# A change to a kernel

A Trainium2 kernel in Tile for eight cores. Each change is traced through the code before it is run; then its result is given, and at the end why.

## The inputs

From the reference program:

~~~python
D_MODEL = 1024
BATCH = 1
SEQ = 1024
DEPTH = 1
NSA_HEADS = 8
NSA_KV_GROUPS = 2
NSA_HEAD_DIM = 64
NSA_REP = NSA_HEADS // NSA_KV_GROUPS
NSA_BRANCHES = 3
CMP_STRIDE = 16
CMP_BLOCK = 2 * CMP_STRIDE
CMP_HIDDEN = 2 * NSA_HEAD_DIM
SLC_BLOCK = 64
SLC_TOPK = 8
WINDOW = 512
Q_BLOCK = 128
RET_HEADS = 4
RET_HEAD_DIM = 128
RET_CHUNK = 128
N_BRANCH = 2
BRANCH_WIDTH = NSA_HEADS * NSA_HEAD_DIM
D_FF = -(-8 * D_MODEL // (3 * 256)) * 256
EPS = 1e-6
NEG_INF = -1e9
FORCE_BONUS = 1e4
Q_W = NSA_HEADS * NSA_HEAD_DIM
KV_W = NSA_BRANCHES * 2 * NSA_KV_GROUPS * NSA_HEAD_DIM
NSA_GATE_W = NSA_HEADS * NSA_BRANCHES
RET_W = 4 * RET_HEADS * RET_HEAD_DIM
MERGE_W = N_BRANCH * D_MODEL
N_IN = Q_W + KV_W + NSA_GATE_W + RET_W + MERGE_W
kernel_name = 'hybrid_nsa_retention_block'
_drawn_inputs = setup_float32
def setup_float32(seed: int = 0) -> dict:
    key = jax.random.key(0)
    ks = jax.random.split(key, 16)
    f32 = jnp.float32
    def nrm(k, shape, scale):
        return jax.random.normal(k, shape, f32) * scale
    def gain(k, shape):
        return 1.0 + 0.01 * jax.random.normal(k, shape, f32)
    L, dh = DEPTH, NSA_HEAD_DIM
    return {
        'x': jax.random.normal(ks[0], (BATCH, SEQ, D_MODEL), f32),
        'norm1_g': gain(ks[1], (L, D_MODEL)),
        'w_in': nrm(ks[2], (L, D_MODEL, N_IN), D_MODEL ** -0.5),
        'nsa_q_norm': gain(ks[3], (L, dh)),
        'nsa_k_norm': gain(ks[4], (L, NSA_BRANCHES, dh)),
        'cmp_pe': nrm(ks[5], (L, 2, CMP_BLOCK, dh), 0.1),
        'cmp_w1': nrm(ks[6], (L, 2, CMP_BLOCK, dh, CMP_HIDDEN), (CMP_BLOCK * dh) ** -0.5),
        'cmp_w2': nrm(ks[7], (L, 2, CMP_HIDDEN, dh), CMP_HIDDEN ** -0.5),
        'ret_gn_g': gain(ks[8], (L, RET_HEADS, RET_HEAD_DIM)),
        'w_branch': nrm(ks[9], (L, N_BRANCH, BRANCH_WIDTH, D_MODEL), BRANCH_WIDTH ** -0.5),
        'w_out': nrm(ks[10], (L, D_MODEL, D_MODEL), D_MODEL ** -0.5),
        'norm2_g': gain(ks[11], (L, D_MODEL)),
        'ffn_w_gate': nrm(ks[12], (L, D_MODEL, D_FF), D_MODEL ** -0.5),
        'ffn_w_up': nrm(ks[13], (L, D_MODEL, D_FF), D_MODEL ** -0.5),
        'ffn_w_down': nrm(ks[14], (L, D_FF, D_MODEL), D_FF ** -0.5),
    }
def setup_float32(seed=0):
    import zlib
    import numpy as np
    out = dict(_drawn_inputs(seed))
    spreads = {}
    factors = {'norm1_g': 6.837,
     'nsa_q_norm': 8.0,
     'nsa_k_norm': 8.0,
     'cmp_pe': 3.299,
     'ret_gn_g': 8.0,
     'norm2_g': 8.0}
    for name, (base, spread) in spreads.items():
        noise = np.random.default_rng([zlib.crc32(name.encode()), seed]).standard_normal(out[name].shape)
        drawn = base * np.exp(spread * noise) if base else spread * noise
        out[name] = jnp.asarray(drawn.astype(out[name].dtype))
    for name, factor in factors.items():
        out[name] = (out[name] * factor).astype(out[name].dtype)
    return out
def setup_inputs():
    return {k: jnp.asarray(v).astype(jnp.bfloat16) for k, v in setup_float32(0).items()}
~~~

## The kernel

This version passes the check below. Parts that the changes do not touch are left out, as marked.

~~~python
import numpy as np
import ml_dtypes
import concourse.bass as bass
from concourse import mybir
BF = mybir.dt.bfloat16
F32 = mybir.dt.float32
AF = mybir.ActivationFunctionType
OP = mybir.AluOpType
AX = mybir.AxisListType
NEG = -1e9
EPS = 1e-6
def input_shard_spec():
    return {"x": (None, ("core_a", "core_b", "hbm"), None)}
def _tables():
    bf = ml_dtypes.bfloat16
    p = np.arange(128)
    h2, i = p // 64, p % 64
    cf, cb, qa = [], [], []
    for pid in range(8):
        g, j, r = pid // 4, pid % 4, pid // 2
        gam = 1.0 - 2.0 ** (-5.0 - r)
        F = [np.stack([np.full(128, gam ** 128.0), (h2 == 0) * 1.0, (h2 == 1) * 1.0], 1)]
        B = []
        s = np.arange(4)
        n = np.arange(63)
# ... lines 26 to 32 stand in the diff
        bon = np.where(jb > cur, NEG, np.where(forced, 1e4, 0.0))
# ... lines 34 to 39 stand in the diff
        diag = np.where(kk[None, :] <= q[:, None], 0.0, NEG)
        lo = np.where(kk[None, :] > q[:, None], 0.0, NEG)
        B += [diag, lo]
        for m in (diag, lo):
            mt = m.T.reshape(2, 128, 128)
            B.append(mt.transpose(1, 0, 2)[:, :, 0:64].reshape(128, 128))
        B.append(np.broadcast_to(gam ** (p + 1.0), (128, 128)))
        A = np.zeros((128, 4, 2, 32))
        for hp in range(2):
            A[:, :, hp, 0] = A[:, :, hp, 1] = (2.0 ** -(4.0 * g + 2 * h2 + hp + 1))[:, None]
        B.append(A[:, 0].reshape(128, 64))
        cb.append(np.concatenate(B, 1))
        qa.append(A.transpose(3, 1, 2, 0).reshape(32, 1024))
# ... lines 53 to 56 left out
    ce = 16 * np.arange(64) + 31
    ka[0, 1024:], ka[1, 1024:] = 128 * (ce // 128), ce % 128
# ... lines 59 to 64 left out
    cp = np.concatenate([np.eye(128), ov], 1)
    return (np.stack(cf).astype(np.float32), np.stack(cb).astype(bf), np.stack(qa).astype(bf), ka.astype(bf), cp.astype(bf), kd.astype(np.float32))
def kernel(tc, ins, outs):
    from contextlib import ExitStack
    nc = tc.nc
    V, S, G, T = nc.vector, nc.scalar, nc.gpsimd, nc.tensor
# ... lines 71 to 78 left out
    cpd = nc.inline_tensor(cp_np, name="cpd")
    kdd = nc.inline_tensor(kd_np, name="kdd")
    NP = cp_np.shape[1]
    NF, NB = cf_np.shape[2], cb_np.shape[2]
    groups = [list(range(8))]
    win = ins["w_in"][0].rearrange("(k p) n -> p k n", p=128)
    es = ExitStack()
    with es:
        cst = es.enter_context(tc.sbuf_pool(name="cst", bufs=1, side="left"))
        per = es.enter_context(tc.sbuf_pool(name="per", bufs=1, side="right", reuse_waits="tile"))
        ps = es.enter_context(tc.psum_pool(name="ps", bufs=1))
        S.preload_act_table_set("natural_log_exp_and_others")
# ... lines 91 to 98 stand in the diff
        def wdma(out, in_):
            n = out.shape[1] // 2
            for h in range(2):
                sdma(out[:, h * n:(h + 1) * n], in_[:, h * n:(h + 1) * n])
        rings = [(per, "w8", 9)]
        def w8(shape):
            p_, tag, n = rings[-1]
            return p_.tile(shape, BF, name=tag, tag=tag, bufs=n)
        def bank(tag="S"):
            return ps.tile([128, 512], F32, name=tag, tag=tag, bufs=2)
        def bankb(tag="tr"):
            return ps.tile([128, 1024], BF, name=tag, tag=tag, bufs=1)
        def bank1(tag="acc"):
            return ps.tile([128, 512], F32, name=tag, tag=tag, bufs=1)
        rab = cst.tile([128, 8, 32], F32, name="rab")
        rq = cst.tile([128, 8, 256], BF, name="rq")
        KT = [cst.tile([96, 1024], BF, name=f"KT{b}") for b in range(2)]
        vaug = cst.tile([128, 8, 194], BF, name="vaug")
        rret = cst.tile([128, 8, 512], BF, name="rret")
        rr = cst.tile([128, 8, 128], BF, name="rr")
        ry = cst.tile([128, 8, 128], BF, name="ry")
        KTr = [KT[b][0:64, :].rearrange("p (r f) -> p r f", r=8) for b in range(2)]
        es2 = ExitStack()
        cc = es2.enter_context(tc.collective(replica_groups=groups, shared_outs=[rab[:], rq[:], KTr[0], KTr[1], vaug[:], rret[:], rr[:], ry[:]], sems=7))
# ... lines 123 to 126 left out
        at_ = attp.__enter__()
        early = tc.sbuf_pool(name="early", bufs=1, side="right")
        ep = early.__enter__()
        g1B = ep.tile([128, 1024], BF, name="g1B")
        sdma(g1B[:], ins["norm1_g"][0].partition_broadcast(128))
        cbp = cst.tile([128, NP], BF, name="cbp")
        ld(out=cbp[:], in_=cpd[:, :])
        def wcols(c0, n):
            t_ = w8([128, 8, n])
            if n > 256:
                wdma(t_[:], win[:, :, c0:c0 + n])
            else:
                sdma(t_[:], win[:, :, c0:c0 + n])
            return t_
# ... lines 141 to 143 left out
        ld(out=gq[:, 0:1], in_=ins["nsa_q_norm"][0].rearrange("(d o) -> d o", o=1))
        ld(out=gq[:, 1:4], in_=ins["nsa_k_norm"][0].rearrange("b d -> d b"))
        wzg = ep.tile([128, 8, 24], BF, name="wzg")
        ld(out=wzg[:], in_=win[:, :, 1280:1304])
        wc = wcols(512, 256)
        pe = ep.tile([32, 2, 64], BF, name="pe")
        ld(out=pe[:], in_=ins["cmp_pe"][0].rearrange("v l d -> l v d"))
        w1 = w8([128, 32, 128])
        for kv in range(2):
            for lh in range(2):
                sdma(w1[kv * 64:(kv + 1) * 64, lh * 16:(lh + 1) * 16], ins["cmp_w1"][0, kv].rearrange("l d f -> d l f")[:, lh * 16:(lh + 1) * 16])
        QT = [at_.tile([96, 4, 2, 2, 64], BF, name=f"QT{b}") for b in range(2)]
        KC = at_.tile([96, 64], BF, name="KC")
        for b in (1, 0):
            ld(out=KT[b][64:96, :], in_=kad[:, 0:1024])
        ld(out=KC[64:96, :], in_=kad[:, 1024:1088])
        ld(out=QT[1][64:96].rearrange("p a b c d -> p (a b c d)"), in_=qad[ds(pid, 1), :, :].rearrange("o p c -> p (o c)"))
        cb = at_.tile([128, NB], BF, name="cb")
        sdma(cb[:], cbd[ds(pid, 1), :, :].rearrange("o p c -> p (o c)"))
        w2 = at_.tile([128, 2, 64], BF, name="w2")
        ld(out=w2[:], in_=ins["cmp_w2"][0].rearrange("v f d -> f v d"))
        kdec = cst.tile([128, 4], F32, name="kdec")
# ... lines 166 to 209 stand in the diff
        eps = cst.tile([128, 1], F32, name="eps")
        V.memset(eps[:], EPS)
        oned = cst.tile([128, 128], BF, name="oned")
        V.memset(oned[:], 1.0 / 128)
        qm = ep.tile([128, 8, 256], BF, name="qm")
        vmt = ep.tile([128, 8, 194], BF, name="vm")
        vm = vmt[:, :, 0:130].rearrange("p s (b d) -> p s b d", b=2)
        G.memset(vmt[:], 1.0)
        rm = ep.tile([128, 8, 4, 128], BF, name="rm")
        G.memset(rm[:, :, 2:4, :], 0.0)
        def rs_(t_):
            S.activation(t_, t_, AF.Ln, bias=eps[0:t_.shape[0], :])
            S.activation(t_, t_, AF.Exp, scale=-0.5)
        es.enter_context(tc.manual_schedule(engines={mybir.EngineType.PE, mybir.EngineType.Activation, mybir.EngineType.DVE, mybir.EngineType.Pool}))
        ss = cst.tile([128, 1], F32, name="ss")
        h = ep.tile([128, 1024], BF, name="h")
        S.activation(h[:], x_t[:], AF.Square, scale=1.0 / 32, accum_out=ss[:])
        rs_(ss[:])
        hT = cst.tile([128, 8, 128], BF, name="hT")
        tp = bankb()
        for n in range(2):
            hs = slice(n * 512, (n + 1) * 512)
            V.scalar_tensor_tensor(h[:, hs], x_t[:, hs], ss[:], g1B[:, hs], OP.mult, OP.mult)
        for k in range(8):
            T.transpose(tp[:, k * 128:(k + 1) * 128], h[:, k * 128:(k + 1) * 128], ident)
        for n in range(2):
            V.tensor_copy(hT[:, n * 4:n * 4 + 4].rearrange("p a b -> p (a b)"), tp[:, n * 512:(n + 1) * 512])
        def rowproj(w, n, tag="Z"):
            pt = bank(tag)
            for k in range(8):
                T.matmul(pt[:, 0:n], lhsT=hT[:, k], rhs=w[:, k, 0:n], start=(k == 0), stop=(k == 7))
            return pt
        def colproj(pt, w, c):
            for k in range(8):
                T.matmul(pt[:, c * 128:(c + 1) * 128], lhsT=w[:, k, c * 128:(c + 1) * 128], rhs=hT[:, k], start=(k == 0), stop=(k == 7))
# ... lines 245 to 250 stand in the diff
        qsm = ep.tile([128, 8], F32, name="qsm")
        qh = ep.tile([128, 8, 64], BF, name="qh")
        S.activation(qsq[:], pqv, AF.Square, scale=0.125)
        V.tensor_reduce(qsm[:], qsq[:], AX.X, OP.add)
        rs_(qsm[:])
        pkvb = rowproj(wkv, 512)
        for n in range(2):
            V.tensor_tensor(qh[:, n * 4:n * 4 + 4], pqv[:, n * 4:n * 4 + 4], qsm[:, n * 4:n * 4 + 4].unsqueeze(2).to_broadcast([128, 4, 64]), OP.mult)
        pkv = pkvb[:].rearrange("p (b v g d) -> p b v g d", b=2, v=2, g=2)
        kh = ep.tile([128, 2, 2, 64], BF, name="kh")
        ksq = ep.tile([128, 2, 2, 64], F32, name="ksq")
        ksm = ep.tile([128, 2, 2], F32, name="ksm")
# ... lines 263 to 295 stand in the diff
                    V.tensor_scalar(km[:, b, gg * 4:(gg + 1) * 4, :], src, kg[:, b + 1:b + 2], None, OP.mult)
        nk = 0
# ... lines 298 to 331 stand in the diff
                    c = part * 16
                    T.matmul(pts[kv][:, c:c + 16], lhsT=w1[kv * 64:(kv + 1) * 64, part * 16 + l, :], rhs=kvp[kv * 64:(kv + 1) * 64, part, :, l], start=(l == 0), stop=(l == 15))
        hab = ep.tile([128, 8, 4, 8], F32, name="hab")
# ... lines 335 to 343 stand in the diff
                pt = bank("Z")
                for c in range(4):
                    colproj(pt, wr[n], c)
                src = pt[:].rearrange("p (r c) -> p r c", r=4)
                for hf in range(2):
                    if n == 0:
                        S.copy(rmv[:, :, hf, 0, :], src)
                    else:
                        S.mul(rmv[:, :, hf, 1, :], src, 128.0 ** -0.5)
            else:
                pt = rowproj(wr[2], 512)
                src = pt[:].rearrange("p (r h c) -> p r h c", r=4, h=2)
                for hf in range(2):
                    cs_ = slice(hf * 64, (hf + 1) * 64)
                    S.copy(rmv[:, :, hf, 2, cs_], src[:, :, hf, :])
                for hf in range(2):
                    cs_ = slice(hf * 64, (hf + 1) * 64)
                    V.tensor_tensor(rmv[:, :, hf, 3, cs_], src[:, :, hf, :], kdec[:].unsqueeze(2).to_broadcast([128, 4, 64]), OP.mult)
                inc = cc.remote_dma_broadcast_einops(rret[:], rm[:].rearrange("p s a c -> p s (a c)"), remote_sem=cc.sems[4], rearrange=a2a)
# ... lines 363 to 388 stand in the diff
        gav = vaug[:].rearrange("p (s b) f -> p s b f", b=2)[:, :, ds((pid // 2) % 2, 1), :]
        def gates():
            sgD = at_.tile([128, 4, 2, 64], BF, name="sgD")
            V.tensor_copy(sgD[64:76], gav[64:76, :, :, 130:194].to_broadcast([12, 4, 2, 64]))
            tg = bankb()
            for s in range(4):
                T.transpose(tg[:, s * 12:(s + 1) * 12], sgD[64:76, s].rearrange("p a i -> p (a i)"), ident[64:76, 64:76])
# ... lines 396 to 414 stand in the diff
            hv = hid0[:].rearrange("p (v a) n -> p v a n", a=2)
            V.tensor_tensor(hid[:], hv[:, :, 0, 0:63], hv[:, :, 1, 1:64], OP.add)
            ge = at_.tile([128, 2, 63], F32, name="ge")
            V.tensor_tensor(ge[:], hid[:], hid[:], OP.mult)
# ... lines 419 to 484 stand in the diff
                for hp in range(2):
                    a = s * 2 + hp
                    T.matmul(pOc[:, a * 64:(a + 1) * 64], lhsT=PTc[0:63, s, hp], rhs=VC[0:63, :], start=True, stop=True)
            yc_ = at_.tile([128, 4, 2, 64], F32, name="yc_")
            V.tensor_tensor(yc_[:], pOc[:].rearrange("p (s h d) -> p s h d", s=4, h=2), gt[:, :, :, 0:1].to_broadcast([128, 4, 2, 64]), OP.mult)
            G.tensor_tensor(ya[:], ya[:], yc_[:], OP.add)
        def aug_write(b, s0, s1):
            tA = bankb()
            for s in range(s0, s1):
                for hp in range(2):
                    c = (s * 2 + hp) * 128
                    T.transpose(tA[64:96, c:c + 128], A[:, b, s, hp, :], ident)
            S.copy(QT[b][64:96, s0:s1].rearrange("p a b c d -> p (a b c d)"), tA[64:96, s0 * 256:s1 * 256])
        yT = cst.tile([128, 8, 128], BF, name="yT")
# ... lines 499 to 503 left out
        def max_group(b, s, m):
            kq = kgroups(b, s)[m]
            K = 83 if b == 0 else 67
            pt = bank("S")
# ... lines 508 to 513 left out
        def att_aug(b, s):
            V.tensor_reduce(A[:, b, s, :, 2], pm[:, b, s, :, 0:len(kgroups(b, s))], AX.X, OP.max, negate=True)
            aug_write(b, s, s + 1)
        PTs = {}
        def exp_group(b, s, m):
# ... lines 519 to 522 left out
            pt = bank("T")
# ... lines 524 to 529 left out
        def att_pv(b, s):
            kgs = kgroups(b, s)
            PT = PTs[b, s]
            po = bank1()
            for hp in range(2):
                for m, kq in enumerate(kgs):
                    for kt in range(2):
                        T.matmul(po[:, hp * 65:(hp + 1) * 65], lhsT=PT[:, m, kt, hp * 128:(hp + 1) * 128], rhs=vaug[:, kq * 2 + kt, b * 65:(b + 1) * 65],
                                 start=(m == 0 and kt == 0), stop=(m == len(kgs) - 1 and kt == 1))
            pov = po[:, 0:130].rearrange("p (h d) -> p h d", h=2)
            cd = at_.tile([128, 2], F32, name="cd", tag="cd", bufs=2)
            V.reciprocal(cd[:], pov[:, :, 64])
            V.tensor_tensor(cd[:], cd[:], gt[:, s, :, b + 1], OP.mult)
            if b == 1:
                V.tensor_tensor(ya[:, s], pov[:, :, 0:64], cd[:].unsqueeze(2).to_broadcast([128, 2, 64]), OP.mult)
            else:
                for hp in range(2):
                    V.scalar_tensor_tensor(ya[:, s, hp], pov[:, hp, 0:64], cd[:, hp:hp + 1], ya[:, s, hp], OP.mult, OP.add)
        def zipped(a, b):
            na, nb = (len(kgroups(*a)) if a else 0), (len(kgroups(*b)) if b else 0)
            for m in range(max(na, nb)):
                if m < na:
                    max_group(*a, m)
                if m < nb:
                    exp_group(*b, m)
        def att_fin(s):
            yb = at_.tile([128, 128], BF, name="yb", tag="yb", bufs=2)
            V.tensor_copy(yb[:], ya[:, s].rearrange("p h d -> p (h d)"))
            ty = bankb()
            T.transpose(ty[:, 0:128], yb[:], ident)
            V.tensor_copy(yT[:, 2 * s:2 * s + 2, :], ty[:, 0:128].unsqueeze(1).to_broadcast([128, 2, 128]))
        rv4 = rret[:].rearrange("p r (a c) -> p r a c", a=4)
        oT = cst.tile([128, 8, 128], BF, name="oT")
        st = at_.tile([128, 8, 128], F32, name="st")
        stb = at_.tile([128, 8, 128], BF, name="stb")
# ... lines 565 to 585 stand in the diff
            pt = bank("Z")
            for c in range(4):
                T.matmul(pt[:, c * 128:(c + 1) * 128], lhsT=rv4[:, n * 4 + c, 1, :], rhs=rv4[:, n * 4 + c, 0, :], start=True, stop=True)
            at = at_.tile([128, 4, 128], BF, name="at", tag="at", bufs=2)
            V.tensor_tensor(at[:], pt[:].rearrange("p (c i) -> p c i", c=4), DT.unsqueeze(1).to_broadcast([128, 4, 128]), OP.mult)
            ret_at.append(at)
        def ret4(n):
            po = bank("Z")
            for c in range(4):
                ch = n * 4 + c
                if ch > 0:
                    T.matmul(po[:, c * 128:(c + 1) * 128], lhsT=stb[:, ch], rhs=qdT[:, ch], start=True, stop=False)
                T.matmul(po[:, c * 128:(c + 1) * 128], lhsT=rv4[:, ch, 2, :], rhs=ret_at[n][:, c], start=(ch == 0), stop=True)
            S.copy(oT[:, n * 4:(n + 1) * 4].rearrange("p a b -> p (a b)"), po[:])
            if n == 1:
                inc = cc.remote_dma_broadcast_einops(rr[:], oT[:], remote_sem=cc.sems[5], rearrange=a2a)
                cc.wait_inc(cc.sems[5], inc, acquire=[rr[:]])
        yr = cst.tile([128, 4, 128], BF, name="yr")
        yrf = yr[:].rearrange("p a b -> p (a b)")
        yc = cst.tile([128, 512], F32, name="yc")
        yR = cst.tile([128, 4, 128], BF, name="yR")
        def gn1():
            rv = rr[:].rearrange("p (r h) f -> p r h f", h=2)
            V.tensor_tensor(yr[:], rv[:, :, 0], rv[:, :, 1], OP.add)
            pmu = bank("Z")
            T.matmul(pmu[:], lhsT=oned[:], rhs=yrf, start=True, stop=True)
            V.tensor_tensor(yc[:], yrf, pmu[:], OP.subtract)
        def gn2():
            ysq = at_.tile([128, 512], BF, name="ysq")
            S.activation(ysq[:], yc[:], AF.Square)
            pv = bank("Z")
            T.matmul(pv[:], lhsT=oned[:], rhs=ysq[:], start=True, stop=True)
            yrs = at_.tile([128, 512], F32, name="yrs")
            S.activation(yrs[:], pv[:], AF.Ln, bias=eps[:])
            S.activation(yrs[:], yrs[:], AF.Exp, scale=-0.5)
            V.tensor_tensor(yc[:], yc[:], yrs[:], OP.mult)
            V.tensor_tensor(yR[:].rearrange("p a b -> p (a b)"), yc[:], sgr[:].rearrange("p a b -> p (a b)"), OP.mult)
        def free_early():
            early.__exit__(None, None, None)
            er = es.enter_context(tc.sbuf_pool(name="er", bufs=1, side="right", reuse_waits="tile"))
            rings.append((er, "w8b", 3))
# ... lines 627 to 691 stand in the diff
        fdn = []
        def load_dn(b):
            t_ = w8([128, 4, 1024]) if b < 5 else lp.tile([128, 2, 1024], BF, name="fd5")
            wdma(t_[:, 0:len_(b)], ffd[2][:, b * 4:b * 4 + len_(b), :])
            fdn.append(t_)
        for b in range(2):
            load_dn(b)
        rings.append(rings[0])
        for n in range(6 + 3, 12):
            load_gu(n)
        rings.pop()
        load_dn(2)
        load_dn(3)
        rings.append(rings[0])
        load_dn(4)
        rings.pop()
        load_dn(5)
        mx = lp.tile([128, 8, 128], BF, name="mx")
        def branch(br, n):
            u = bank("S" if br else "T")
# ... lines 712 to 728 left out
        for n in range(2):
            pt = bank("Z")
# ... lines 731 to 752 left out
        for b in range(6):
            nch = len_(b)
            W = nch * 128
# ... lines 756 to 765 left out
        every = [per.tile([128, 8, 512], BF, name="w8", tag="w8", bufs=9) for n in range(2)]
# ... lines 767 to 781 left out
~~~

## The check

Each version is built for the chip and then run in the instruction-level simulator with its race detector on. The run must end, and the outputs must be finite and agree with the reference within bounds. A version can fail by a data race, a semaphore race, a deadlock, NaN or inf, wrong values, a read of memory that it has not written, or a refusal by the build. The simulator fills memory that was never written with NaN and refuses most reads of bytes that still belong to an earlier tile. Tile gives a tile its slot at its first write; tiles of one tag take their slots in the order in which the code first writes them, while other ready work may be reordered; a deadlock over slots is found when the kernel is built. The race detector takes semaphore waits and drains, with what follows from them, as order. Queue order serves between TensorE's matmuls and transposes, except in the row-tile case below; on another engine it does not order a compute instruction's write after an earlier compute instruction's read, whatever the distance. It also counts as data races, when nothing orders them, two engines on one PSUM bank and 32-partition quadrant, reads included; two matmuls from different row tiles of one tiling mode into one bank and quadrant; and two Pool instructions in which different Q7 cores both read or both write the same 16 partitions, the cores being counted from each operand's start partition. A wait on an engine's compute instruction covers its earlier compute instructions. Most reads of SBUF or PSUM bytes last written under another tensor's name are refused, padding included.

## Change 1, to the kernel above

~~~diff
--- before.py
+++ after.py
@@ -26,7 +26,6 @@
         t = 256 * s[None, :] + 64 * j + i[:, None]
         ok = ((16 * n[None, None, :] + 31) <= t[:, :, None]).reshape(128, 252)
         B.append(np.where(ok, 0.0, NEG))
-        B.append(ok * 1.0)
         jb = np.arange(16)[None, None, :]
         cur = (4 * s + j)[None, :, None]
         forced = (jb == 0) | (jb == cur) | (jb == cur - 1)
@@ -34,6 +33,8 @@
         F.append(np.broadcast_to(bon, (128, 4, 16)).reshape(128, 64))
         rel = p[None, :] - p[:, None]
         F.append(np.where(rel >= 0, gam ** np.maximum(rel, 0.0), 0.0))
+        F.append(ok.reshape(128, 4, 63).any(2) * 1.0)
+        F.append((i[:, None] == i[None, :]) * 1.0)
         cf.append(np.concatenate(F, 1))
         kk = np.arange(256)
         q = 64 * j + i
@@ -91,8 +92,11 @@
         ld = nc.sync.dma_start
         stream = []
         Sync = mybir.DependencyInfo(mybir.DependencyClass.Sync, mybir.DependencyReason.DATA)
+        gate = []
         def sdma(out, in_):
             ins_ = ld(out=out, in_=in_)
+            if gate:
+                tc.add_manual_dep(ins_.ins, gate.pop().ins.name, Sync, reason="send first")
             if len(stream) >= 3:
                 tc.add_manual_dep(ins_.ins, stream[-3].ins.name, Sync, reason="pace")
             stream.append(ins_)
@@ -166,44 +170,18 @@
         ld(out=kdec[:], in_=kdd[:, :])
         cf = at_.tile([128, NF], F32, name="cf")
         ld(out=cf[:], in_=cfd[ds(pid, 1), :, :].rearrange("o p c -> p (o c)"))
-        wr = [wcols(1304 + n * 512, 512) for n in range(3)]
         gn = cst.tile([128, 4], BF, name="gn")
         ld(out=gn[:], in_=ins["ret_gn_g"][0].rearrange("r e -> e r"))
-        zw = [wcols(2840 + n * 512, 512) for n in range(5)]
-        wbr = []
-        for n in (1, 0):
-            t_ = w8([128, 4, 1024])
-            wdma(t_[:], ins["w_branch"][0, n].rearrange("(k p) d -> p k d", p=128))
-            wbr.insert(0, t_)
-        wo = []
-        for n in range(2):
-            t_ = w8([128, 4, 1024])
-            wdma(t_[:], ins["w_out"][0].rearrange("(k p) d -> p k d", p=128)[:, n * 4:(n + 1) * 4, :])
-            wo.append(t_)
-        g2B = cst.tile([128, 1024], BF, name="g2B")
-        ld(out=g2B[:], in_=ins["norm2_g"][0].partition_broadcast(128))
-        ffd = [ins["ffn_w_gate"][0].rearrange("(k p) n -> p k n", p=128), ins["ffn_w_up"][0].rearrange("(k p) n -> p k n", p=128),
-               ins["ffn_w_down"][0].rearrange("(k p) n -> p k n", p=128)]
-        def len_(b):
-            return 4 if b < 5 else 2
-        fgu = []
-        def load_gu(n):
-            b, i = n // 2, n % 2
-            W = len_(b) * 128
-            t_ = w8([128, 8, 512])
-            wdma(t_[:, :, 0:W], ffd[i][:, :, b * 512:b * 512 + W])
-            fgu.append(t_)
-        for n in range(6):
-            load_gu(n)
         gC, hm0, hm1 = (cf[:, c:c + 1] for c in range(3))
         bonus = cf[:, 3:67].rearrange("p (s j) -> p s j", s=4)
         DT = cf[:, 67:195]
         cmask = cb[:, 0:252].rearrange("p (s n) -> p s n", s=4)
-        cval = cb[:, 252:504].rearrange("p (s n) -> p s n", s=4)
-        mrow = [cb[:, 504:760], cb[:, 760:1016]]
-        mT = [cb[:, 1016 + m * 128:1144 + m * 128].rearrange("p (k i) -> p k i", k=2) for m in range(2)]
-        qdB = cb[:, 1272:1400]
-        Ainit = cb[:, 1400:1464]
+        mrow = [cb[:, 252:508], cb[:, 508:764]]
+        mT = [cb[:, 764 + m * 128:892 + m * 128].rearrange("p (k i) -> p k i", k=2) for m in range(2)]
+        qdB = cb[:, 1020:1148]
+        Ainit = cb[:, 1148:1212]
+        rowok = cf[:, 195:199]
+        fold = cf[:, 199:327]
         ident = cbp[:, 0:128]
         one = cst.tile([128, 1], F32, name="one")
         V.memset(one[:], 1.0)
@@ -245,6 +223,7 @@
         kg = cst.tile([64, 3], F32, name="kg")
         V.tensor_scalar(kg[:], gq[:, 1:4], 0.125, None, OP.mult)
         V.tensor_tensor(kg[:], kg[:], gq[:, 0:1].to_broadcast([64, 3]), OP.mult)
+        wr = [wcols(1304, 512)]
         pq = rowproj(wq, 512)
         qsq = ep.tile([128, 8, 64], F32, name="qsq")
         pqv = pq[:].rearrange("p (h d) -> p h d", d=64)
@@ -263,33 +242,34 @@
         S.activation(ksq[:], pkv[:, :, 0], AF.Square, scale=0.125)
         V.tensor_reduce(ksm[:], ksq[:], AX.X, OP.add)
         rs_(ksm[:])
-        tq = bankb()
+        tqs = [bank(t_)[:].bitcast(BF) for t_ in ("S", "S")]
         for gg in range(2):
             for hp in range(2):
                 for h2 in range(2):
-                    c = gg * 4 + hp * 2 + h2
-                    T.transpose(tq[0:64, c * 128:(c + 1) * 128], qh[:, gg * 4 + h2 * 2 + hp, :], ident)
+                    c = hp * 2 + h2
+                    T.transpose(tqs[gg][0:64, c * 128:(c + 1) * 128], qh[:, gg * 4 + h2 * 2 + hp, :], ident)
         qmv = qm[:].rearrange("p (g a b) (h i) -> p g a b h i", g=2, a=2, h=4)
-        tqv = tq[:].rearrange("p (g h b i) -> p g h b i", g=2, h=4, b=2)
-        for gg in range(2):
-            for jl in range(2):
-                (V.tensor_copy if gg else S.copy)(qmv[0:64, gg, :, jl], tqv[0:64, gg, :, jl, :].unsqueeze(1).to_broadcast([64, 2, 4, 64]))
+        for jl in range(2):
+            for gg in (1, 0):
+                src = tqs[gg][0:64, 0:512].rearrange("p (h b i) -> p h b i", h=4, b=2)
+                (V.tensor_copy if gg else S.copy)(qmv[0:64, gg, :, jl], src[:, :, jl, :].unsqueeze(1).to_broadcast([64, 2, 4, 64]))
         n2 = cc.remote_dma_broadcast_einops(rq[0:64], qm[0:64], remote_sem=cc.sems[0], rearrange=a2a)
         cc.wait_inc(cc.sems[0], n2, acquire=[rq[0:64]])
+        pc_ = bank("Z")
+        for gg in range(2):
+            for kv in range(2):
+                for k in range(8):
+                    T.matmul(pc_[kv * 64:(kv + 1) * 64, gg * 128:(gg + 1) * 128], lhsT=wc[:, k, kv * 128 + gg * 64:kv * 128 + gg * 64 + 64], rhs=hT[:, k], start=(k == 0), stop=(k == 7))
         V.tensor_tensor(kh[:], pkv[:, :, 0], ksm[:].unsqueeze(3).to_broadcast([128, 2, 2, 64]), OP.mult)
+        tks = [bank("T")[:].bitcast(BF) for b in range(2)]
+        for gg in range(2):
+            for b in (1, 0):
+                T.transpose(tks[b][0:64, gg * 128:(gg + 1) * 128], kh[:, b, gg, :], ident)
         pzg = rowproj(wzg, 24, "S")
-        tk = bank("T")[:].bitcast(BF)
-        for b in (1, 0):
-            for gg in range(2):
-                c = (b * 2 + gg) * 128
-                T.transpose(tk[0:64, c:c + 128], kh[:, b, gg, :], ident)
-        sg = ep.tile([128, 24], F32, name="sg")
-        V.tensor_scalar(sg[:], pzg[:, 0:24], -1.0, 80.0, OP.mult, OP.min)
-        S.activation(sg[:], sg[:], AF.Exp)
         km = ep.tile([64, 2, 8, 128], BF, name="km")
         for gg in range(2):
             for b in (1, 0):
-                src = tk[0:64, (b * 2 + gg) * 128:(b * 2 + gg + 1) * 128].unsqueeze(1).to_broadcast([64, 4, 128])
+                src = tks[b][0:64, gg * 128:(gg + 1) * 128].unsqueeze(1).to_broadcast([64, 4, 128])
                 if b:
                     S.activation(km[:, b, gg * 4:(gg + 1) * 4, :], src, AF.Copy, scale=kg[:, b + 1:b + 2])
                 else:
@@ -298,34 +278,32 @@
         for b in (1, 0):
             nk += cc.remote_dma_broadcast_einops(KTr[b], km[:, b], remote_sem=cc.sems[1], rearrange=a2a)
         cc.wait_inc(cc.sems[1], nk, acquire=[KTr[0], KTr[1]])
+        sg = ep.tile([128, 24], F32, name="sg")
+        V.tensor_scalar(sg[:], pzg[:, 0:24], -1.0, 80.0, OP.mult, OP.min)
+        S.activation(sg[:], sg[:], AF.Exp)
+        tpe = bankb()
+        for kv in range(2):
+            T.transpose(tpe[kv * 64:(kv + 1) * 64, 0:32], pe[:, kv, :], ident[0:32, 0:32])
+        peT = ep.tile([128, 32], F32, name="peT")
+        V.tensor_copy(peT[:], tpe[:, 0:32])
         V.tensor_scalar(sg[:], sg[:], 1.0, None, OP.add)
         sgb = ep.tile([128, 24], BF, name="sgb")
         with nc.allow_low_precision("gates"):
             V.reciprocal(sgb[:], sg[:])
+        tg = bankb()
+        for gg in range(2):
+            T.transpose(tg[64:76, gg * 128:(gg + 1) * 128], sgb[:, gg * 12:(gg + 1) * 12], ident)
+        kvp = ep.tile([128, 2, 16, 16], BF, name="kvp")
+        for part in range(2):
+            V.tensor_tensor(kvp[:, part], pc_[:, 0:256].rearrange("p (c l) -> p c l", l=16), peT[:, part * 16:(part + 1) * 16].unsqueeze(1).to_broadcast([128, 16, 16]), OP.add)
         for gg in range(2):
             S.copy(vm[:, gg * 4:(gg + 1) * 4, :, 0:64], pkv[:, :, 1, gg, :].unsqueeze(1).to_broadcast([128, 4, 2, 64]))
-        tg = bank("T")[:].bitcast(BF)
-        for gg in range(2):
-            T.transpose(tg[64:76, gg * 128:(gg + 1) * 128], sgb[:, gg * 12:(gg + 1) * 12], ident)
         vmv = vmt[:].rearrange("p (g a b) f -> p g a b f", g=2, a=2)
         for gg in range(2):
             V.tensor_copy(vmv[64:76, gg, :, :, 130:194], tg[64:76, gg * 128:gg * 128 + 128].rearrange("p (b i) -> p b i", b=2).unsqueeze(1).to_broadcast([12, 2, 2, 64]))
         nv = cc.remote_dma_broadcast_einops(vaug[:], vmt[:], remote_sem=cc.sems[2], rearrange=a2a)
         cc.wait_inc(cc.sems[2], nv, acquire=[vaug[:]])
-        pt = bank("Z")
-        for gg in range(2):
-            for kv in range(2):
-                for k in range(8):
-                    T.matmul(pt[kv * 64:(kv + 1) * 64, gg * 128:(gg + 1) * 128], lhsT=wc[:, k, kv * 128 + gg * 64:kv * 128 + gg * 64 + 64], rhs=hT[:, k], start=(k == 0), stop=(k == 7))
-        tpe = bankb()
-        for kv in range(2):
-            T.transpose(tpe[kv * 64:(kv + 1) * 64, 0:32], pe[:, kv, :], ident[0:32, 0:32])
-        peT = ep.tile([128, 32], F32, name="peT")
-        V.tensor_copy(peT[:], tpe[:, 0:32])
-        kvp = ep.tile([128, 2, 16, 16], BF, name="kvp")
-        for part in range(2):
-            V.tensor_tensor(kvp[:, part], pt[:, 0:256].rearrange("p (c l) -> p c l", l=16), peT[:, part * 16:(part + 1) * 16].unsqueeze(1).to_broadcast([128, 16, 16]), OP.add)
-        pts = [bank("S"), bank("S")]
+        pts = [bank("T"), bank("S")]
         for kv in range(2):
             for part in range(2):
                 for l in range(16):
@@ -335,9 +313,37 @@
         for kv in range(2):
             pv_ = pts[kv][:, 0:32].rearrange("p (a g c) -> p a g c", a=2, g=2)
             for gg in range(2):
-                V.tensor_copy(hab[:, gg * 4:(gg + 1) * 4, kv * 2:kv * 2 + 2], pv_[:, :, gg, :].unsqueeze(1).to_broadcast([128, 4, 2, 8]))
+                S.copy(hab[:, gg * 4:(gg + 1) * 4, kv * 2:kv * 2 + 2], pv_[:, :, gg, :].unsqueeze(1).to_broadcast([128, 4, 2, 8]))
         n1 = cc.remote_dma_broadcast_einops(rab[:], hab[:].rearrange("p s a c -> p s (a c)"), remote_sem=cc.sems[3], rearrange=a2a)
         cc.wait_inc(cc.sems[3], n1, acquire=[rab[:]])
+        gate.append(cc.last_trigger)
+        wr += [wcols(1304 + n * 512, 512) for n in (1, 2)]
+        zw = [wcols(2840 + n * 512, 512) for n in range(5)]
+        wbr = []
+        for n in (1, 0):
+            t_ = w8([128, 4, 1024])
+            wdma(t_[:], ins["w_branch"][0, n].rearrange("(k p) d -> p k d", p=128))
+            wbr.insert(0, t_)
+        wo = []
+        for n in range(2):
+            t_ = w8([128, 4, 1024])
+            wdma(t_[:], ins["w_out"][0].rearrange("(k p) d -> p k d", p=128)[:, n * 4:(n + 1) * 4, :])
+            wo.append(t_)
+        g2B = cst.tile([128, 1024], BF, name="g2B")
+        ld(out=g2B[:], in_=ins["norm2_g"][0].partition_broadcast(128))
+        ffd = [ins["ffn_w_gate"][0].rearrange("(k p) n -> p k n", p=128), ins["ffn_w_up"][0].rearrange("(k p) n -> p k n", p=128),
+               ins["ffn_w_down"][0].rearrange("(k p) n -> p k n", p=128)]
+        def len_(b):
+            return 4 if b < 5 else 2
+        fgu = []
+        def load_gu(n):
+            b, i = n // 2, n % 2
+            W = len_(b) * 128
+            t_ = w8([128, 8, 512])
+            wdma(t_[:, :, 0:W], ffd[i][:, :, b * 512:b * 512 + W])
+            fgu.append(t_)
+        for n in range(6):
+            load_gu(n)
         rmv = rm[:].rearrange("p (r h) a c -> p r h a c", h=2)
         def ret_proj(n):
             if n < 2:
@@ -363,26 +369,29 @@
                 cc.wait_inc(cc.sems[4], inc, acquire=[rret[:]])
         gz = cst.tile([128, 16, 128], BF, name="gz")
         sgr = cst.tile([128, 4, 128], F32, name="sgr")
-        def zm_proj(n):
+        zcs = {}
+        def zm_a(n):
             pt = bank("Z")
             for c in range(4):
                 colproj(pt, zw[n], c)
-            zc = at_.tile([128, 512], F32, name="zc", tag="zc", bufs=1)
+            zcs[n] = zc = at_.tile([128, 512], F32, name="zc", tag="zc", bufs=2)
             V.tensor_scalar(zc[:], pt[:], -43.0, None, OP.max)
-            ze = at_.tile([128, 512], F32, name="ze", tag="ze", bufs=2)
+        def zm_b(n):
+            zc = zcs[n]
+            ze = at_.tile([128, 512], F32, name="ze", tag="ze", bufs=1)
             S.activation(ze[:], zc[:], AF.Exp, scale=-1.0)
             S.activation(ze[:], ze[:], AF.Ln, bias=one[:])
             if n == 0:
                 S.activation(ze[:], ze[:], AF.Exp, scale=-1.0)
-                V.tensor_tensor(ze[:], zc[:], ze[:], OP.mult)
-                V.tensor_tensor(sgr[:], ze[:].rearrange("p (r c) -> p r c", r=4), gn[:].unsqueeze(2).to_broadcast([128, 4, 128]), OP.mult)
+                G.tensor_tensor(ze[:], zc[:], ze[:], OP.mult)
+                G.tensor_tensor(sgr[:], ze[:].rearrange("p (r c) -> p r c", r=4), gn[:].unsqueeze(2).to_broadcast([128, 4, 128]), OP.mult)
             else:
                 S.activation(gz[:, (n - 1) * 4:n * 4].rearrange("p a b -> p (a b)"), ze[:], AF.Exp, scale=-1.0)
         A = at_.tile([128, 2, 4, 2, 32], BF, name="A")
         gt = at_.tile([128, 4, 2, 3], F32, name="gt")
         gtv = gt[:].rearrange("p s a b -> p s (a b)")
         rqv = rq[:].rearrange("p (s b) f -> p s b f", b=2)[:, :, ds((pid // 2) % 2, 1), :]
-        for b in (1, 0):
+        def qt_copy(b):
             V.tensor_copy(QT[b][0:64].rearrange("p s a b i -> p s (a b i)"), rqv[0:64].rearrange("p s o f -> p s (o f)"))
         for b in (1, 0):
             V.tensor_copy(A[:, b].rearrange("p s h c -> p s (h c)"), Ainit.unsqueeze(1).to_broadcast([128, 4, 64]))
@@ -396,19 +405,16 @@
             sgv = tg[:, 0:48].rearrange("p (s h c) -> p s h c", s=4, h=2)
             V.tensor_scalar(gtv, sgv[:, :, 0, :], hm0, None, OP.mult)
             V.scalar_tensor_tensor(gtv, sgv[:, :, 1, :], hm1, gtv, OP.mult, OP.add)
-        ovf_t = cst.tile([64, 16], F32, name="ovf_t")
-        V.tensor_copy(ovf_t[0:63, :], cbp[0:63, 128:144])
-        ovf = ovf_t[0:63, :]
+        ovb = cbp[0:63, 128:144]
         ya = at_.tile([128, 4, 2, 64], F32, name="ya")
         VC = at_.tile([64, 64], BF, name="VC")
         cm = at_.tile([128, 8], F32, name="cm")
         ce = at_.tile([128, 504], F32, name="ce")
-        ce4 = ce[:].rearrange("p (s h n) -> p s h n", s=4, h=2)
         cev = ce[:].rearrange("p (a n) -> p a n", a=8)
         PTc = at_.tile([64, 4, 2, 2, 64], BF, name="PTc")
-        psm = at_.tile([64, 4, 64], F32, name="psm")
         imp = at_.tile([128, 4, 16], F32, name="imp")
-        def cmp1():
+        cs_ = {}
+        def cmp1a():
             hid0 = at_.tile([128, 4, 64], F32, name="hid0")
             V.tensor_copy(hid0[:].rearrange("p a (r c) -> p a r c", r=8), rab[:].rearrange("p r (a c) -> p a r c", a=4))
             hid = at_.tile([128, 2, 63], F32, name="hid")
@@ -419,66 +425,78 @@
             V.tensor_scalar(ge[:], ge[:], 0.044715, 1.0, OP.mult, OP.add)
             V.tensor_tensor(ge[:], ge[:], hid[:], OP.mult)
             V.tensor_scalar(ge[:], ge[:], -2.0 * 0.7978845608028654, 43.0, OP.mult, OP.min)
+            cs_["hid"], cs_["ge"] = hid, ge
+        def cmp1b():
+            ge = cs_["ge"]
             S.activation(ge[:], ge[:], AF.Exp)
             S.activation(ge[:], ge[:], AF.Ln, bias=one[:])
             S.activation(ge[:], ge[:], AF.Exp, scale=-1.0)
+        def cmp1c():
             hg = at_.tile([128, 2, 63], BF, name="hg")
-            V.tensor_tensor(hg[:], hid[:], ge[:], OP.mult)
-            return hg
-        def cmp2(hg):
-            pc = bank("T")
+            V.tensor_tensor(hg[:], cs_["hid"][:], cs_["ge"][:], OP.mult)
+            pc = bank1()
             for kv in range(2):
                 T.matmul(pc[0:63, kv * 64:(kv + 1) * 64], lhsT=hg[:, kv, :], rhs=w2[:, kv, :], start=True, stop=True)
+            cs_["pc"] = pc
+        def cmp2a():
+            pc = cs_["pc"]
             kcs = at_.tile([64, 1], F32, name="kcs")
             kcj = at_.tile([64, 64], F32, name="kcj")
             S.activation(kcj[0:63, :], pc[0:63, 0:64], AF.Square, scale=0.125, accum_out=kcs[0:63, :])
             rs_(kcs[0:63, :])
             kch = at_.tile([64, 64], BF, name="kch")
             V.tensor_scalar(kch[0:63, :], pc[0:63, 0:64], kcs[0:63, :], None, OP.mult)
-            S.copy(VC[0:63, :], pc[0:63, 64:128])
-            return kch
-        def cmp3(kch):
+            V.tensor_copy(VC[0:63, :], pc[0:63, 64:128])
+            cs_["kch"] = kch
+        def cmp3():
             tkc = bankb()
-            T.transpose(tkc[0:64, 0:63], kch[0:63, :], ident[0:63, 0:63])
+            T.transpose(tkc[0:64, 0:63], cs_["kch"][0:63, :], ident[0:63, 0:63])
             V.tensor_scalar(KC[0:64, 0:63], tkc[0:64, 0:63], kg[:, 0:1], None, OP.mult)
-        def cmp4():
+        def cmp4a():
             pS = bank("T")
             for s in range(4):
                 for hp in range(2):
                     c = (s * 2 + hp) * 63
-                    T.matmul(pS[:, c:c + 63], lhsT=QT[1][0:66, s, hp], rhs=KC[0:66, 0:63], start=True, stop=True)
-            V.tensor_tensor(ce4, pS[:, 0:504].rearrange("p (s h n) -> p s h n", s=4, h=2), cmask.unsqueeze(2).to_broadcast([128, 4, 2, 63]), OP.add)
-            V.tensor_reduce(cm[:], cev, AX.X, OP.max)
-            V.tensor_tensor(cev, cev, cm[:].unsqueeze(2).to_broadcast([128, 8, 63]), OP.subtract)
+                    T.matmul(pS[:, c:c + 63], lhsT=QT[1][0:66, s, hp], rhs=KC[0:66, 0:63], start=True, stop=False)
+                    T.matmul(pS[:, c:c + 63], lhsT=ident, rhs=cmask[:, s], start=False, stop=True)
+            pSv = pS[:, 0:504].rearrange("p (a n) -> p a n", a=8)
+            V.tensor_reduce(cm[:], pSv, AX.X, OP.max)
+            V.tensor_tensor(cev, pSv, cm[:].unsqueeze(2).to_broadcast([128, 8, 63]), OP.subtract)
+        def cmp4b():
             S.activation(ce[:], ce[:], AF.Exp)
+        def cmp4c():
             V.tensor_reduce(cm[:], cev, AX.X, OP.add)
             V.reciprocal(cm[:], cm[:])
-            V.tensor_tensor(ce4, ce4, cval.unsqueeze(2).to_broadcast([128, 4, 2, 63]), OP.mult)
+            V.tensor_tensor(cm[:].rearrange("p (s h) -> p s h", s=4), cm[:].rearrange("p (s h) -> p s h", s=4), rowok.unsqueeze(2).to_broadcast([128, 4, 2]), OP.mult)
             cp = at_.tile([128, 8, 64], BF, name="cp")
             V.tensor_tensor(cp[:, :, 0:63], cev, cm[:].unsqueeze(2).to_broadcast([128, 8, 63]), OP.mult)
-            return cp
-        def cmp5(cp):
-            tP = bankb()
-            for a in range(8):
-                T.transpose(tP[0:63, a * 128:(a + 1) * 128], cp[:, a, 0:63], ident)
-            V.tensor_reduce(psm[0:63], tP[0:63, :].rearrange("p (s h i) -> p s i h", s=4, h=4), AX.X, OP.add)
-            S.copy(PTc[0:63].rearrange("p a b c d -> p (a b c d)"), tP[0:63, :])
-            psd = at_.tile([64, 4, 2, 64], F32, name="psd")
-            V.tensor_copy(psd[0:63], psm[0:63].unsqueeze(2).to_broadcast([63, 4, 2, 64]))
-            return psd
-        def cmp6(psd):
-            pI = bank("T")
+            cs_["cp"] = cp
+        def cmp5():
+            tPs = [bankb(), bank("Z")[:].bitcast(BF)]
+            for n in range(2):
+                for a in range(4):
+                    T.transpose(tPs[n][0:63, a * 128:(a + 1) * 128], cs_["cp"][:, n * 4 + a, 0:63], ident)
+            for n in range(2):
+                (S.copy if n else V.tensor_copy)(PTc[0:63, 2 * n:2 * n + 2].rearrange("p a b c d -> p (a b c d)"), tPs[n][0:63, 0:512])
+        def cmp6a():
+            pI = bank("Z")
             for s in range(4):
-                T.matmul(pI[:, s * 16:(s + 1) * 16], lhsT=psd[0:63, s].rearrange("p a i -> p (a i)"), rhs=ovf, start=True, stop=True)
-            V.tensor_tensor(imp[:], pI[:, 0:64].rearrange("p (s j) -> p s j", s=4), bonus, OP.add)
+                for hp in range(2):
+                    T.matmul(pI[:, s * 16:(s + 1) * 16], lhsT=PTc[0:63, s, hp], rhs=ovb, start=(hp == 0), stop=(hp == 1))
+            i1 = at_.tile([128, 64], F32, name="i1")
+            V.tensor_copy(i1[:], pI[:, 0:64])
+            cs_["pI"] = pI
+            T.matmul(pI[:, 64:128], lhsT=fold, rhs=i1[:], start=True, stop=True)
+        def cmp6b():
+            V.tensor_tensor(imp[:], cs_["pI"][:, 64:128].rearrange("p (s j) -> p s j", s=4), bonus, OP.add)
             t8 = at_.tile([128, 4, 8], F32, name="t8")
             irep = at_.tile([128, 4, 16], F32, name="irep")
             for s in range(4):
                 V.max(out=t8[:, s], in_=imp[:, s])
+            for s in range(4):
                 V.match_replace(out=irep[:, s], in_to_replace=t8[:, s], in_values=imp[:, s], imm_value=-3e38)
             V.tensor_tensor(imp[:], imp[:], irep[:], OP.is_equal)
-            for hp in range(2):
-                V.tensor_scalar(A[:, 0, :, hp, 3:19], imp[:], NEG, None, OP.mult)
+            V.tensor_scalar(A[:, 0, :, :, 3:19], imp[:].unsqueeze(2).to_broadcast([128, 4, 2, 16]), NEG, None, OP.mult)
         def cmp7():
             pOc = bank("T")
             for s in range(4):
@@ -565,21 +583,25 @@
         qdT = at_.tile([128, 8, 128], BF, name="qdT")
         kr = at_.tile([128, 8, 128], BF, name="kr")
         def ret1():
-            V.tensor_tensor(qdT[:], rv4[:, :, 0, :], qdB.unsqueeze(1).to_broadcast([128, 8, 128]), OP.mult)
+            G.tensor_tensor(qdT[:], rv4[:, :, 0, :], qdB.unsqueeze(1).to_broadcast([128, 8, 128]), OP.mult)
             tk = bankb()
             for c in range(8):
                 T.transpose(tk[:, c * 128:(c + 1) * 128], rv4[:, c, 1, :], ident)
             S.copy(kr[:].rearrange("p a b -> p (a b)"), tk[:])
-        def ret2():
+        rst = []
+        def ret2a():
+            for n in range(2):
+                pt = bank("Z")
+                rst.append(pt)
+                for c in range(n * 4, min(n * 4 + 4, 7)):
+                    T.matmul(pt[:, (c % 4) * 128:(c % 4 + 1) * 128], lhsT=kr[:, c], rhs=rv4[:, c, 3, :], start=True, stop=True)
+        def ret2b():
             for c in range(7):
-                if c % 4 == 0:
-                    pt = bank("Z")
-                cc_ = slice((c % 4) * 128, (c % 4 + 1) * 128)
-                T.matmul(pt[:, cc_], lhsT=kr[:, c], rhs=rv4[:, c, 3, :], start=True, stop=True)
+                src = rst[c // 4][:, (c % 4) * 128:(c % 4 + 1) * 128]
                 if c == 0:
-                    V.tensor_copy(st[:, 1], pt[:, cc_])
+                    V.tensor_copy(st[:, 1], src)
                 else:
-                    V.scalar_tensor_tensor(st[:, c + 1], st[:, c], gC, pt[:, cc_], OP.mult, OP.add)
+                    V.scalar_tensor_tensor(st[:, c + 1], st[:, c], gC, src, OP.mult, OP.add)
             G.tensor_copy(stb[:, 1:8], st[:, 1:8])
         ret_at = []
         def ret3(n):
@@ -627,65 +649,104 @@
             for n in range(6, 9):
                 load_gu(n)
         w, c = 1, 0
-        zipped((w, 0), None)
-        zipped((w, 1), None)
-        att_aug(w, 0)
+        M, E, P, Au, F = max_group, exp_group, att_pv, att_aug, att_fin
+        V.tensor_copy(A[:, 1].rearrange("p s h c -> p s (h c)"), Ainit.unsqueeze(1).to_broadcast([128, 4, 64]))
+        qt_copy(1)
+        M(w, 0, 0)
+        M(w, 1, 0)
+        M(w, 1, 1)
+        Au(w, 0)
         gates()
-        zipped((w, 2), (w, 0))
-        att_aug(w, 1)
-        hg = cmp1()
+        M(w, 2, 0)
+        cmp1a()
+        cmp1b()
+        E(w, 0, 0)
+        M(w, 2, 1)
+        Au(w, 1)
+        cmp1c()
+        M(w, 2, 2)
+        cmp2a()
+        E(w, 1, 0)
+        E(w, 1, 1)
+        cmp3()
+        Au(w, 2)
+        P(w, 0)
+        cmp4a()
         ret_proj(0)
-        zipped((w, 3), (w, 1))
-        att_pv(w, 0)
-        att_aug(w, 2)
-        kch = cmp2(hg)
-        zipped(None, (w, 2))
-        cmp3(kch)
-        att_pv(w, 1)
+        M(w, 3, 0)
+        cmp4b()
+        E(w, 2, 0)
+        qt_copy(0)
+        V.tensor_copy(A[:, 0].rearrange("p s h c -> p s (h c)"), Ainit.unsqueeze(1).to_broadcast([128, 4, 64]))
+        cmp4c()
+        E(w, 2, 1)
+        M(w, 3, 1)
+        E(w, 2, 2)
+        cmp5()
+        M(w, 3, 2)
         ret_proj(1)
-        att_aug(w, 3)
-        cp = cmp4()
+        cmp6a()
+        Au(w, 3)
+        P(w, 1)
+        cmp6b()
+        E(w, 3, 0)
+        E(w, 3, 1)
         ret_proj(2)
         free_early()
-        zipped(None, (w, 3))
-        att_pv(w, 2)
-        psd = cmp5(cp)
-        zm_proj(0)
-        cmp6(psd)
-        att_pv(w, 3)
+        P(w, 2)
+        aug_write(0, 3, 4)
+        E(w, 3, 2)
+        for m in range(4):
+            M(c, 3, m)
+        zm_a(0)
+        P(w, 3)
         cmp7()
-        aug_write(0, 0, 4)
-        zm_proj(1)
-        zipped((c, 3), None)
+        aug_write(0, 0, 3)
+        Au(c, 3)
+        zm_b(0)
+        for m in range(3):
+            M(c, 2, m)
+            E(c, 3, m)
+        zm_a(1)
+        E(c, 3, 3)
+        Au(c, 2)
+        zm_b(1)
         ret1()
-        att_aug(c, 3)
-        zipped((c, 2), (c, 3))
-        ret2()
-        att_aug(c, 2)
-        att_pv(c, 3)
-        zipped((c, 1), (c, 2))
+        P(c, 3)
+        M(c, 1, 0)
+        E(c, 2, 0)
+        M(c, 1, 1)
+        E(c, 2, 1)
+        ret2a()
+        E(c, 2, 2)
+        Au(c, 1)
+        ret2b()
+        M(c, 0, 0)
         ret3(0)
-        att_aug(c, 1)
-        att_pv(c, 2)
+        E(c, 1, 0)
+        P(c, 2)
+        E(c, 1, 1)
         ret3(1)
-        zipped((c, 0), (c, 1))
+        Au(c, 0)
+        F(3)
         ret4(0)
-        att_fin(3)
+        E(c, 0, 0)
         ret4(1)
-        att_aug(c, 0)
-        att_pv(c, 1)
-        att_fin(2)
-        zipped(None, (c, 0))
-        zm_proj(2)
-        att_fin(1)
-        att_pv(c, 0)
-        zm_proj(3)
-        att_fin(0)
+        P(c, 1)
+        F(2)
+        zm_a(2)
+        P(c, 0)
+        F(1)
+        F(0)
         inc = cc.remote_dma_broadcast_einops(ry[:], yT[:], remote_sem=cc.sems[6], rearrange=a2a)
         cc.wait_inc(cc.sems[6], inc, acquire=[ry[:]])
+        zm_b(2)
+        zm_a(3)
         gn1()
-        zm_proj(4)
+        zm_a(4)
+        zm_b(3)
         gn2()
+        zm_b(4)
         attp.__exit__(None, None, None)
         lp = es.enter_context(tc.sbuf_pool(name="late", bufs=1, side="left", reuse_waits="tile"))
         rings.append((lp, "w8c", 4))
~~~

### Trace

1. Hunks in order, no judgement.
- Tables: `cb` loses 252 columns (`ok`); `cf` gains 4 (`any(2)`) and 128 (same `i`).
- `sdma`: a `gate` list adds one Sync dependency.
- Load block: `wr[1:]`, `zw`, `wbr`, `wo`, `g2B`, `fgu` move behind the `rab` send; `cb` slices are renumbered.
- `wr = [wcols(1304, 512)]` goes before `pq`.
- Prologue: q transposes go to two S banks, k transposes to two T banks, `tpe`/`tg` to tr, `pc_` to Z, `pts` to T and S; the `hab` copies go to ScalarE.
- `zm_proj` splits into `zm_a`/`zm_b`; tag zc has 2 bufs, ze 1; two products go to Pool; `qt_copy` becomes a function.
- cmp chain: split; mask added by matmul; `rowok`, `i1`, `fold` are new.
- `ret1` product goes to Pool; `ret2` splits; the main order is rewritten.

2. Table offsets. `F` is 3 + 64 + 128 = 195 columns, then 4, then 128, so `rowok = cf[:, 195:199]` and `fold = cf[:, 199:327]` fit. `B` is 252, 256, 256, 128, 128, 128, 64: starts 0, 252, 508, 764, 892, 1020, 1148, end 1212. `mrow`, `mT`, `qdB` and `Ainit` match. `NF` and `NB` come from the arrays. `ok` is not reassigned before its use in the printed lines.

3. w8 ring. Does moving the loads upset the slots? Creation order is still the earlier weights, `wr` 0..2, `zw` 0..4, `wbr`, `wo`, `fgu`. Only `wc` and `w1` are printed before `wr`, the rest being in omitted lines 141 to 143; relative order has not changed. `zm_a` consumes `zw` in order 0..4 and `ret_proj` consumes `wr` 0..2.

4. Gate. `gate.append(cc.last_trigger)` comes after the `rab` send; the first half of `wr[1]` pops it. That send needs `hab`, then `pts`, then `w1`/`kvp`, all loaded by DMAs written earlier, and no producer of `hab` reads `wr[1]`. No cycle. Whether the object carries `.ins` cannot be read from the printed lines; the use matches that of `stream[-3]`.

5. Prologue banks: S, T, Z two each, tr and acc one each, eight in all.
- S: `tqs[0]`, `tqs[1]`, then `pzg`, needing one of their slots free; their copies are written earlier. `pts[1]` needs an S slot free; `tqs[1]`, read by V, and `pzg` are both last read earlier.
- T: `tks[0]`, `tks[1]`, `pts[0]`; the `km` reads come before.
- Z: `pq`, `pkvb`, `pc_`; `pq` is last read by the `qh` products, written before `pc_`. `pkvb` and `pc_` stay live together, two slots, until the `vm` and `kvp` reads.
- tr: `tp`, `tpe`, `tg`; the `peT` copy precedes `tg`.
In each case the last reader precedes the next writer in code order, so the manual order is not circular.

6. Prologue indices. `qmv[0:64, gg, :, jl]` is [64,2,4,64]; `src[:, :, jl, :]` is [64,4,64], unsqueezed and broadcast. Column `hp*2+h2` agrees with the old `gg*4+hp*2+h2` minus the group part. `tks[b]` holds two 128-column groups; both are read. `pts[0]` takes lhsT partitions 0-63 and `pts[1]` 64-127: different row tiles, but different banks, so no collision.

7. Does `cmp4a` accumulate properly? The first matmul has `start=True`, K=66; the second, `lhsT=ident, rhs=cmask[:, s]`, adds with `start=False` to the same 63 columns. The next pair's `start=True` clears bits in the whole bank but not data, as the Trainium skill's PSUM page states, and the former pair is complete. The two matmuls are on TensorE, both start at row 0 and both need more than 64 rows. Closed.

8. Values without `cval`. With any valid key the masked ones give exp(-1e9) = 0. With none, all entries lie near -1e9, the largest gives exp(0) = 1, the sum is finite and positive, and `rowok` = 0 zeroes the row through `cm`. Same result as before. `cm` reshaped (s h) against `rowok` broadcast [128,4,2] agrees.

9. `cmp5`/`cmp6a`. `tPs[n]` holds a = 4n..4n+3, copied into `PTc[:, 2n:2n+2]`: s = 2n, 2n+1. `pI` columns s*16 sum over hp, with rows (h2, i). `fold[p, m] = (p%64 == m%64)` adds rows i and i+64 and gives the sum on both halves, as the old reduction over four heads with its duplicate did. fp32 operands stood in the old product too. `fold`'s matmul writes `pI[:, 64:128]` while V reads 0:64: is that a bank conflict? It takes `i1`, which that V copy produces, so it waits; V's later read of 64:128 waits for the matmul.

10. `cmp6b` writes `A[:, 0, :, :, 3:19]` from `imp` broadcast [128,4,2,16]; the second `A[:, 0]` initialisation is earlier, after `qt_copy(0)`, so no selection is overwritten. `A[:, 1]` is refilled before `Au(w, 0)`.

11. QT order. `M(c, 3, m)` with K=83 reads `QT[0]` rows 64-82 at s=3: written by `aug_write(0, 3, 4)` after `cmp6b`; rows 0-63 by `qt_copy(0)`. For s = 0..2, `aug_write(0, 0, 3)` precedes `M(c, 2, 0)`. It leaves out s=3, where `Au(c, 3)` rewrites after the M's. For b=1, rows 64-95 come from `qad`, and each `Au(w, s)` follows all M of that s. Every E follows its own Au.

12. Group counts. `kgroups` is omitted; calls give w: 1, 2, 3, 3 and c: 1, 2, 3, 4 for both M and E, consistent with 256-key groups and a 512 window. All E of a pair precede its P. At most two probability tiles are live: w0/w1, w1/w2, w2/w3, c2/c1, c1/c0; the old order also kept two (w0 with w1). The first write of w3 follows `P(w, 1)`.

13. Main banks. acc: `pc` is read in `cmp2a` before `P(w, 0)`. T: `pS` ends in `cmp4a`; `pOc` in `cmp7`. Z: `cmp5` is done before `ret_proj(1)`; `pI` lives from `cmp6a` to `cmp6b` with no other Z between. `ret2a` takes both Z slots; until `ret2b` only T and tr are used, and `ret3(0)` comes after. No slot cycle.

14. zc/ze. zc0, zc1, zc2 (after `zm_b(0)`), zc3, zc4: the slot of zc2 is free since `zm_b(2)` precedes `zm_a(4)`. ze has one slot and each `zm_b` ends before the next begins; Pool's two products for n=0 end before `zm_b(1)` writes.

15. Pool operands. `ze`, `zc`, `gn`, `sgr`, `rv4`, `qdB`, `qdT` are all SBUF, start partition 0, so cores keep their own partitions. `qdT` waits for `rret`, whose send in `ret_proj(2)` is earlier. `ya` is complete for all s before `cmp7`, since `P(w, 3)` precedes it.

16. Space: ovf_t, psm and psd go (64 B, 1 KiB, 2 KiB); `i1` adds 256 B; `cf` +528 B, `cb` -504 B; zc/ze balance. No growth.

17. Weighing: no fault is certain or likely. The riskiest new access is the second write into the `pI` bank beside V's read, closed by `rhs=i1[:]`. The remaining doubt is `cc.last_trigger` and the omitted tag sizes. The forecast is a pass.

Verdict before the run: it passes the check (chance of passing: 83 in 100).

### Result

The version passed the check.

## Why change 1 passed

A near version read memory that it had not written, or went out of bounds:

~~~text
concourse.bass_interp.WorkerFailure: Worker process crashed during simulation: 1 (exit code 1), 2 (exit code 1), 3 (exit code 1), 4 (exit code 1), 5 (exit code 1), 6 (exit code 1), 7 (exit code 1), 8 (exit code 1)
Worker 1 raised RuntimeError: Attempt to read data for sbuf tensor ya_471 (id: 77) accessed memory that's partially uninitialized
(The other workers' errors are in this exception's `raised`, and on stderr.)
~~~

From that version to this one:

~~~diff
--- before.py
+++ after.py
@@ -699,7 +699,7 @@
         for m in range(4):
             M(c, 3, m)
-        cmp7()
         zm_a(0)
         P(w, 3)
+        cmp7()
         aug_write(0, 0, 3)
         Au(c, 3)
~~~

The place that did break in the near version is where `cmp7()` stands in the rewritten main order. `cmp7` ends with `G.tensor_tensor(ya[:], ya[:], yc_[:], OP.add)`, which reads all four `s` slices of `ya`. Each slice is first written by the window branch of `att_pv`, under `if b == 1:`, as `V.tensor_tensor(ya[:, s], ...)`; no printed line clears `ya` beforehand. So the add needs `P(w, 0)` to `P(w, 3)` written first.

Here `P(w, 3)` comes directly before `cmp7()`, and Tile turns the read after the write into a semaphore wait of Pool on VectorE.

The near version put `cmp7()` before `zm_a(0)` and `P(w, 3)`. Slices 0 to 2 were written by then and slice 3 was not. The message, which names no slice, agrees: `ya_471` "accessed memory that's partially uninitialized". Tile orders a read after the writes traced before it and cannot supply one traced later. The later `P(w, 3)` would also have overwritten slice 3 and dropped its compressed branch, had the run gone on (not run).

The deciding rule, that most reads of never-written bytes are refused, comes from the check and the message; the missing write is seen in the code.

On a chip. No chip run of this version is shown, and a pass in the simulator leaves that open.

The trace in hindsight. The forecast was right. Step 15 decided it: "`ya` is complete for all s before `cmp7`, since `P(w, 3)` precedes it", exactly the order that the near version lacked. The last step ranks the `pI` bank as riskiest instead; the near run points to `ya`.

Step 13 holds: `ret_proj(1)` stands before `cmp6a`, and only `Au(w, 3)` on tr and `P(w, 1)` on acc lie between `cmp6a` and `cmp6b`; between `ret2a` and `ret2b` no call takes a Z bank. One phrase of step 4 is wrong: "all loaded by DMAs written earlier" does not fit `kvp`, which VectorE computes from `pc_` and `peT`; both are made earlier, so its "No cycle" stands.

The result settles the doubt over `cc.last_trigger` in step 4 and the omitted tag sizes. Step 12 inferred `kgroups` from the calls; steps 3 and 13 rested partly on omitted lines.

To carry over. When a main sequence of Tile calls is reordered, check for each whole-tile read, such as an add over all of `ya`, that every slice's first write is written earlier in the code, since Tile cannot order a read after a write traced later.
